# A change to a kernel

A Trainium2 kernel in Tile for eight cores. Each change is traced through the code before it is run; then its result is given, and at the end why.

## The inputs

From the reference program:

~~~python
D_MODEL = 2048
BATCH = 1
SEQ = 256
DEPTH = 1
EPS = 1e-6
CHUNK = 128
A_GROUPS = 8
A_WIDTH = 1024
A_GROUP_DIM = A_WIDTH // A_GROUPS
B_WIDTH = 1024
SHORT_CONV = 3
ATTN_HEADS = 8
ATTN_HEAD_DIM = 128
C_WIDTH = ATTN_HEADS * ATTN_HEAD_DIM
IDX_HEADS = 16
IDX_HEAD_DIM = 64
TOPK_MAX = 256
Q_BLOCK = 128
NUM_BUCKETS = 32
MAX_DISTANCE = 128
NEG_INF = -1e30
SECTION_SIZES = (
    A_WIDTH, A_WIDTH, A_WIDTH,
    B_WIDTH, B_WIDTH, B_WIDTH, B_WIDTH,
    C_WIDTH, C_WIDTH, C_WIDTH, C_WIDTH,
    IDX_HEADS * IDX_HEAD_DIM, IDX_HEAD_DIM, IDX_HEADS,
    D_MODEL, D_MODEL, D_MODEL,
)
IN_COLS = 18512
kernel_name = "hybrid_gated_sgu_shortconv_dsa"
_drawn_inputs = setup_float32
def setup_float32(seed: int = 0) -> dict:
    key = jax.random.key(0)
    ks = jax.random.split(key, 14)
    f32 = jnp.float32
    nrm = lambda k, shape, s: jax.random.normal(k, shape, f32) * s
    return {
        "x": nrm(ks[0], (BATCH, SEQ, D_MODEL), 1.0),
        "norm_g": 1.0 + nrm(ks[1], (DEPTH, D_MODEL), 0.02),
        "w_in": nrm(ks[2], (DEPTH, D_MODEL, IN_COLS), D_MODEL ** -0.5),
        "a_ws": nrm(ks[3], (DEPTH, A_GROUPS, CHUNK, CHUNK), CHUNK ** -0.5),
        "a_b": 1.0 + nrm(ks[4], (DEPTH, A_GROUPS, CHUNK), 0.1),
        "b_conv": nrm(ks[5], (DEPTH, SHORT_CONV, B_WIDTH), SHORT_CONV ** -0.5),
        "p_a": nrm(ks[6], (DEPTH, A_WIDTH, D_MODEL), A_WIDTH ** -0.5),
        "p_b": nrm(ks[7], (DEPTH, B_WIDTH, D_MODEL), B_WIDTH ** -0.5),
        "p_c": nrm(ks[8], (DEPTH, C_WIDTH, D_MODEL), C_WIDTH ** -0.5),
        "w_o": nrm(ks[9], (DEPTH, D_MODEL, D_MODEL), D_MODEL ** -0.5),
        "rel_bias": nrm(ks[10], (NUM_BUCKETS, ATTN_HEADS), 0.5),
        "final_g": 1.0 + nrm(ks[11], (D_MODEL,), 0.02),
    }
def setup_float32(seed=0):
    import zlib
    import numpy as np
    out = dict(_drawn_inputs(seed))
    spreads = {}
    factors = {'norm_g': 3.01, 'final_g': 8.444, 'a_b': 5.079, 'rel_bias': 4.338}
    for name, (base, spread) in spreads.items():
        noise = np.random.default_rng([zlib.crc32(name.encode()), seed]).standard_normal(out[name].shape)
        drawn = base * np.exp(spread * noise) if base else spread * noise
        out[name] = __import__('jax').numpy.asarray(drawn.astype(out[name].dtype))
    for name, factor in factors.items():
        out[name] = (out[name] * factor).astype(out[name].dtype)
    return out
def setup_inputs():
    return {k: jnp.asarray(v).astype(jnp.bfloat16) for k, v in setup_float32(0).items()}
~~~

## The kernel

This version passes the check below.

~~~python
import math
import ml_dtypes
import numpy as np
from concourse import bass, mybir
from concourse.libnrt import PhysicalAddress, get_dma_mask_from_physical, logical_to_physical_core_id
ALL = ("core_a", "core_b", "hbm")
BF = mybir.dt.bfloat16
F32 = mybir.dt.float32
ACT = mybir.ActivationFunctionType
ALU = mybir.AluOpType
AX = mybir.AxisListType
NEG = -1e30
GONE = -3e38
EVEN = (11264, 8192, 1024, 0, 2048, 6144)
ODD = (7168, 10240, 9216, 5120, 4096, 3072)
AHEAD = 9
EARLY = 20
LATE = 42
GATES = (12368, 14416, 16464)
def input_shard_spec():
    return {
        "a_ws": (None, ALL, None, None),
        "a_b": (None, ALL, None),
        "b_conv": (None, None, ALL),
        "p_a": (None, None, ALL),
        "p_b": (None, None, ALL),
        "p_c": (None, None, ALL),
        "w_o": (None, None, ALL),
        "rel_bias": (None, ALL),
        "final_g": (ALL,),
    }
def bf(a):
    return np.ascontiguousarray(np.asarray(a, dtype=np.float32).astype(ml_dtypes.bfloat16))
def bias_runs():
    n = 255 - np.arange(256)
    nf = np.maximum(n, 1).astype(np.float32)
    large = 16 + (np.log(nf / np.float32(16)) / np.float32(math.log(8.0)) * np.float32(16)).astype(np.int32)
    bucket = np.where(n < 16, n, np.minimum(large, 31))
    edges = [0] + [i for i in range(1, 256) if bucket[i] != bucket[i - 1]] + [256]
    return [(lo, hi, int(bucket[lo])) for lo, hi in zip(edges, edges[1:]) if bucket[lo] >= 16]
def consts():
    causal = np.where(np.arange(256)[None, :] <= np.arange(256)[:, None], 0.0, NEG)
    return bf(causal)
def send_pair(tc, cc, recv, src, dst):
    for arm in tc.SwitchCoreId([mybir.EngineType.Pool], n=128):
        base = arm.logical - arm.logical % 8
        me = arm.logical % 8
        phys = tuple(logical_to_physical_core_id(base + r, arm.node_id_4, trn_type="TRN2") for r in range(8))
        par = me & 1
        pa = PhysicalAddress.from_phys(phys[me ^ 1])
        m = get_dma_mask_from_physical(arm.pa.phys, phys[me ^ 1])
        cc.remote_dma_fused([bass.RemoteDMATransfer(dma_engine_mask=m, srcs=[src[:, 1 - par]], dsts=[bass.Dst(dst[:, par], rid=pa.rid, pnc=pa.pnc, write_sem=recv.sem)])])
    cc.wait_inc(recv, 16, acquire=[dst[:]])
class Stream:
    def __init__(self, nc, early, pool, sources, late):
        self.late = late
        self.early = early
        self.nc, self.pool, self.sources, self.tiles = nc, pool, sources, []
    def load(self, last):
        while len(self.tiles) <= min(last, len(self.sources) - 1):
            if len(self.tiles) < LATE:
                pool, name = (self.early, "e") if len(self.tiles) < EARLY else (self.pool, "w")
                t = pool.tile([128, 4, 256], BF, name=name)
            else:
                t = self.late.tile([128, 8, 256], BF, name=f"late{len(self.tiles) - LATE}")
            self.nc.sync.dma_start(out=t[:], in_=self.sources[len(self.tiles)])
            self.tiles.append(t)
    def get(self, i):
        self.load(i + (AHEAD if i >= EARLY else AHEAD - 3))
        return self.tiles[i]
def send_first(tc, cc, messages):
    for arm in tc.SwitchCoreId([mybir.EngineType.Pool], n=128):
        base = arm.logical - arm.logical % 8
        me = arm.logical % 8
        first = logical_to_physical_core_id(base, arm.node_id_4, trn_type="TRN2")
        pa = PhysicalAddress.from_phys(first)
        m = get_dma_mask_from_physical(arm.pa.phys, first)
        for recv, src, dst in messages:
            cc.remote_dma_fused([bass.RemoteDMATransfer(dma_engine_mask=m, srcs=[src], dsts=[bass.Dst(dst[:, me, 0:src.shape[1]], rid=pa.rid, pnc=pa.pnc, write_sem=recv.sem)])])
        if me == 0:
            for recv, src, dst in messages:
                cc.wait_inc(recv, 96, acquire=[dst[:]])
def kernel(tc, ins, outs):
    nc = tc.nc
    x, out = ins["x"][0], outs[0][0]
    w_in = ins["w_in"][0].rearrange("(k p) c -> p k c", p=128)
    causal_np = consts()
    causal_d = nc.inline_tensor(causal_np, name="causal_d")
    scratch = nc.dram_tensor("bias_rows", [23, 512], BF)
    with tc.sbuf_pool(name="sb", bufs=1) as sb, tc.sbuf_pool(name="we", bufs=7) as we, tc.sbuf_pool(name="wp", bufs=10) as wp, tc.sbuf_pool(name="lp", bufs=1) as lp, \
            tc.psum_pool(name="acc", bufs=3) as acc, tc.psum_pool(name="trp", bufs=2) as trp, tc.psum_pool(name="att", bufs=3) as att:
        def T(shape, dt, name):
            return sb.tile(shape, dt, name=name)
        rik = T([64, 8, 32], BF, "rik")
        rq = T([128, 8, 2, 32], BF, "rq")
        r1 = T([128, 2, 3, 256], BF, "r1")
        r2 = T([128, 2, 2, 256], BF, "r2")
        r3 = T([128, 2, 1, 256], BF, "r3")
        rk = T([80, 8, 32], F32, "rk")
        rmask = T([32, 8, 256], BF, "rmask")
        yall = [T([128, 8, 256], BF, f"yall{i}") for i in range(3)]
        mall = [T([128, 8, 128], BF, f"mall{i}") for i in range(4)]
        fin = [T([128, 8, 132], F32, f"fin{i}") for i in range(2)]
        fsq = T([128, 8, 3], F32, "fsq")
        g1 = T([128, 2, 3, 256], BF, "g1")
        g2 = T([128, 2, 2, 256], BF, "g2")
        g3 = T([128, 2, 1, 256], BF, "g3")
        wi_own = T([128, 2, 80], BF, "wi_own")
        xn = T([128, 4, 2, 512], BF, "xn")
        def load_x(eng, b):
            eng.dma_start(out=xn[:, b], in_=x[:, 512 * b:512 * b + 512].rearrange("(h p) c -> p h c", p=128))
        ident_t = T([128, 128], BF, "ident")
        ident = ident_t[:]
        rows = T([16, 128], BF, "rows")
        tapb = T([128, 3], BF, "tapb")
        load_x(nc.sync, 0)
        load_x(nc.scalar, 1)
        nc.scalar.dma_start(out=rows[:], in_=ins["norm_g"][0].rearrange("(k p) -> k p", p=128))
        nc.gpsimd.memset(ident, 0.0)
        nc.gpsimd.affine_select(out=ident, in_=ident, pattern=[[-1, 128]], compare_op=ALU.not_equal, fill=1.0, base=0, channel_multiplier=1)
        zeros = T([128, 512], BF, "zeros")
        nc.vector.memset(zeros[:], 0.0)
        frow = T([23, 512], BF, "frow")
        nc.vector.memset(frow[:, 256:512], NEG)
        warm = T([128, 8], F32, "warm")
        nc.vector.memset(warm[:], 0.0)
        nc.scalar.activation(out=warm[:, 0:1], in_=warm[:, 1:2], func=ACT.Tanh)
        pid = nc.sync.partition_id()
        par = pid % 2
        def pair_cols(j):
            return EVEN[j] + 128 * pid + par * (ODD[j] - EVEN[j] - 128)
        pieces = []
        for col in [pair_cols(j) for j in range(6)] + [g + 256 * pid for g in GATES]:
            pieces += [w_in[:, 4 * b:4 * b + 4, bass.ds(col, 256)] for b in range(4)]
        pieces[0:8] = [pieces[4 * n + b] for b in range(4) for n in range(2)]
        for name in ("p_a", "p_c", "p_b"):
            v = ins[name][0].rearrange("(r p) c -> p r c", p=128)
            pieces += [v[:, 4 * b:4 * b + 4, :] for b in range(2)]
        v = ins["w_o"][0].rearrange("(r p) c -> p r c", p=128)
        pieces += [v[:, 8 * b:8 * b + 8, :] for b in range(2)]
        st_ = Stream(nc, we, wp, pieces, lp)
        st_.load(1)
        load_x(nc.sync, 2)
        st_.load(3)
        load_x(nc.sync, 3)
        st_.load(4)
        rb = T([23, 32], BF, "rb")
        nc.sync.dma_start(out=rb[:], in_=ins["rel_bias"].rearrange("b o -> o b").to_broadcast([23, 32]))
        st_.load(5)
        nc.sync.dma_start(out=wi_own[:], in_=w_in[:, bass.ds(2 * pid, 2), 12288:12368])
        st_.load(6)
        fold = T([128, 128], BF, "fold")
        nc.vector.memset(fold[:], 0.0)
        with nc.allow_low_precision(reason="each sum has one term that is not zero"):
            nc.vector.tensor_reduce(out=fold[:, 0:32], in_=ident.rearrange("p (g j) -> p j g", g=4), axis=AX.X, op=ALU.add)
        for i in range(2):
            nc.vector.memset(fin[i][:], 0.0)
        nc.vector.memset(fin[0][:, 0, 130:131], 1e-6)
        nc.vector.memset(fsq[:], 0.0)
        nc.vector.memset(fsq[:, 0, 2:3], 1e-6)
        causal = T([32, 256], BF, "causal")
        ws = T([128, 128], BF, "ws")
        ab = T([128, 128], BF, "ab")
        with tc.manual_schedule(), tc.collective(replica_groups=[list(range(8))], shared_outs=[t[:] for t in (rik, rq, r1, r2, r3, rk, rmask, *yall, *mall, *fin, fsq)], sems=15) as cc:
            s = cc.sems
            def gather(dst, src, sem):
                cc.remote_dma_broadcast_einops(dst, src, remote_sem=sem, repeat="R p f -> S p R f")
                cc.wait_inc(sem, 16, acquire=[dst])
            ppid = nc.gpsimd.partition_id()
            idle = att.tile([128, 512], F32, name="at")
            for i in range(5):
                nc.tensor.matmul(idle[:], lhsT=zeros[:, 0:128], rhs=zeros[:], start=True, stop=True)
            mhalf = T([128, 2], F32, "mhalf")
            nc.gpsimd.memset(mhalf[:], -0.5)
            iwT = T([96, 32], F32, "iwT")
            iq = T([128, 2, 2, 4, 32], BF, "iq")
            for t in (iwT, iq):
                nc.gpsimd.memset(t[:], 0.0)
            xT = T([128, 16, 256], BF, "xT")
            ss = T([128, 2, 4], F32, "ss")
            junk = T([128, 512], BF, "junk")
            junk2 = T([128, 512], BF, "junk2")
            ps0, ps1 = [acc.tile([128, 2, 256], F32, name="ps") for _ in range(2)]
            def transposes(b):
                pool, name = ((trp, "tp"), (att, "at"))[b % 2]
                tiles = [pool.tile([128, 4, 256], BF, name=name) for _ in range(2)]
                for kk in range(4):
                    for h in range(2):
                        nc.tensor.transpose(tiles[kk % 2][:, kk // 2, 128 * h:128 * h + 128], xn[:, b, h, 128 * kk:128 * kk + 128], ident)
                return tiles
            def scaled(b, tiles):
                for kk in range(4):
                    k = 4 * b + kk
                    if kk % 2:
                        nc.scalar.activation(out=xT[:, k, :], in_=tiles[1][:, kk // 2, :], func=ACT.Copy, scale=gcol[:, k:k + 1])
                    else:
                        nc.vector.tensor_scalar(out=xT[:, k, :], in0=tiles[0][:, kk // 2, :], scalar1=gcol[:, k:k + 1], scalar2=None, op0=ALU.mult)
            def squares(b):
                nc.scalar.activation(out=junk[:], in_=xn[:, b, 0, :], func=ACT.Square, accum_out=ss[:, 0, b:b + 1])
                nc.vector.scalar_tensor_tensor(out=junk2[:], in0=xn[:, b, 1, :], scalar=1.0, in1=xn[:, b, 1, :], op0=ALU.mult, op1=ALU.mult, accum_out=ss[:, 1, b:b + 1])
            def part(ps, base, b, lo=0, hi=4):
                w = st_.get(base + b)
                for kk in range(lo, hi):
                    k = 4 * b + kk
                    for h in range(2):
                        nc.tensor.matmul(ps[:, h, :], lhsT=w[:, kk, 128 * h:128 * h + 128], rhs=xT[:, k, :], start=k == 0 and h == 0, stop=k == 15 and h == 1)
            t0 = transposes(0)
            gp = att.tile([128, 4, 256], BF, name="at")
            nc.tensor.transpose(gp[:, 0, 0:16], rows[0:16, :], ident[0:16, 0:16])
            gcol = T([128, 16], F32, "gcol")
            nc.vector.tensor_copy(out=gcol[:], in_=gp[:, 0, 0:16])
            scaled(0, t0)
            scaled(1, transposes(1))
            squares(0)
            squares(1)
            def both(b):
                part(ps0, b, b)
                part(ps1, b + 1, b)
            both(0)
            scaled(2, transposes(2))
            squares(2)
            both(1)
            squares(3)
            scaled(3, transposes(3))
            both(2)
            part(ps0, 3, 3, 0, 2)
            s2 = T([128, 2], F32, "s2")
            nc.vector.tensor_reduce(out=s2[:], in_=ss[:], axis=AX.X, op=ALU.add)
            nc.vector.tensor_scalar(out=s2[:], in0=s2[:], scalar1=1.0 / 2048, scalar2=1e-6, op0=ALU.mult, op1=ALU.add)
            rstd = T([128, 2], F32, "rstd")
            nc.gpsimd.tensor_tensor(out=rstd[:], in0=s2[:], in1=mhalf[:], op=ALU.pow)
            xk = T([128, 2, 256], BF, "xk")
            nc.gpsimd.tensor_copy(out=xk[:], in_=xT[:, bass.ds(ppid * 2, 2), :])
            xown = T([128, 2, 256], BF, "xown")
            nc.gpsimd.tensor_copy(out=xown[:], in_=xn[:, bass.ds(ppid // 2, 1), :, bass.ds((ppid % 2) * 256, 256)].rearrange("p o h c -> p (o h) c"))
            nc.sync.dma_start(out=causal[:], in_=causal_d[bass.ds(pid * 32, 32), :])
            nc.sync.dma_start(out=ws[:], in_=ins["a_ws"][0, 0])
            rep = T([128, 2, 32], F32, "rep")
            nc.vector.tensor_copy(out=rep[:], in_=rstd[:].unsqueeze(2).to_broadcast([128, 2, 32]))
            rept = T([128, 2, 32], F32, "rept")
            nc.vector.transpose(out=rept[:].rearrange("p h q -> p (h q)"), in_=rep[:].rearrange("p h q -> p (h q)"))
            rbc = T([128, 256], F32, "rbc")
            for a in range(4):
                row = rbc[0:32].rearrange("p (h a q) -> p h a q", h=2, a=4)[:, :, a, :]
                if a < 2:
                    nc.vector.tensor_copy(out=row, in_=rept[32 * a:32 * a + 32])
                else:
                    nc.scalar.activation(out=row, in_=rept[32 * a:32 * a + 32], func=ACT.Copy)
            nc.vector.tensor_copy(out=rbc[32:64], in_=rbc[0:32])
            nc.scalar.activation(out=rbc[64:96], in_=rbc[0:32], func=ACT.Copy)
            nc.vector.tensor_copy(out=rbc[96:128], in_=rbc[0:32])
            rbc2 = rbc[:].unsqueeze(1).to_broadcast([128, 2, 256])
            def evac(dst, ps):
                nc.vector.tensor_tensor(out=dst, in0=ps, in1=rbc2, op=ALU.mult)
            nc.sync.dma_start(out=tapb[:], in_=ins["b_conv"][0].rearrange("t c -> c t"))
            kp = att.tile([128, 512], F32, name="at")
            for k in range(2):
                nc.tensor.matmul(kp[0:80, 0:256], lhsT=wi_own[:, k, :], rhs=xk[:, k, :], start=k == 0, stop=k == 1)
            kpart = T([80, 256], F32, "kpart")
            nc.scalar.activation(out=kpart[:], in_=kp[0:80, 0:256], func=ACT.Copy)
            cc.remote_dma_broadcast_einops(rk[:], kpart[:], remote_sem=s[13], rearrange="R p (S q) -> S p R q")
            cc.wait_inc(s[13], 16, acquire=[rk[:]])
            part(ps0, 3, 3, 2, 4)
            evac(g1[:, :, 0, :], ps0[:])
            cc.remote_dma_broadcast_einops(rq[:], g1[:, :, 0, :], remote_sem=s[1], rearrange="R p h (S q) -> S p R h q")
            cc.wait_inc(s[1], 16, acquire=[rq[:]])
            part(ps1, 4, 3)
            evac(g1[:, :, 1, :], ps1[:])
            def section(base):
                ps = acc.tile([128, 2, 256], F32, name="ps")
                for b in range(4):
                    part(ps, base, b)
                return ps
            ps2 = acc.tile([128, 2, 256], F32, name="ps")
            def part2(b):
                w = st_.get(8 + b)
                for kk in range(4):
                    k = 4 * b + kk
                    for t in range(2):
                        nc.tensor.matmul(ps2[:, t, :], lhsT=xT[:, k, 128 * t:128 * t + 128], rhs=w[:, kk, :], start=k == 0 and t == 0, stop=k == 15 and t == 1)
            part2(0)
            part2(1)
            iko = T([64, 32], BF, "iko")
            with nc.allow_low_precision(reason="the sums of eight float32 terms are rounded once"):
                nc.vector.tensor_reduce(out=iko[:], in_=rk[0:64].rearrange("p r q -> p q r"), axis=AX.X, op=ALU.add)
                nc.vector.tensor_reduce(out=iwT[64:80, :], in_=rk[64:80].rearrange("p r q -> p q r"), axis=AX.X, op=ALU.add)
            gather(rik[:], iko[:], s[0])
            for lo, hi, bucket in bias_runs():
                nc.gpsimd.tensor_copy(out=frow[:, lo:hi], in_=rb[:, bucket:bucket + 1].to_broadcast([23, hi - lo]))
            nc.gpsimd.tensor_copy(out=frow[:, 240:256], in_=rb[:, 15::-1])
            wsm = T([128, 128], BF, "wsm")
            nc.gpsimd.affine_select(out=wsm[:], in_=ws[:], pattern=[[-1, 128]], compare_op=ALU.is_ge, fill=0.0, base=0, channel_multiplier=1)
            part2(2)
            iwt = T([32, 32], F32, "iwt")
            nc.vector.transpose(out=iwt[:], in_=iwT[64:96, :])
            hw = T([128, 4], F32, "hw")
            for a in range(4):
                nc.vector.tensor_copy(out=hw[32 * a:32 * a + 32, :], in_=iwt[:, 4 * a:4 * a + 4])
            part2(3)
            for t in range(2):
                nc.scalar.activation(out=g1[:, :, 2, 128 * t:128 * t + 128], in_=ps2[:, t, :].rearrange("p (h c) -> p h c", h=2), func=ACT.Copy, scale=rstd[:, t:t + 1])
            send_pair(tc, cc, s[2], g1, r1)
            nc.gpsimd.tensor_copy(out=r1[:, bass.ds(ppid % 2, 1)], in_=g1[:, bass.ds(ppid % 2, 1)])
            bias = T([128, 256], BF, "bias")
            masked = [T([128, 128], BF, "masked0"), T([128, 256], BF, "masked1")]
            ikT = T([128, 256], BF, "ikT")
            for t in range(2):
                nc.vector.tensor_tensor(out=ikT[64 * t:64 * t + 64, :], in0=rik[:].rearrange("p r f -> p (r f)"), in1=rbc[0:64, :], op=ALU.mult)
            for t in range(2):
                half = slice(64 * t, 64 * t + 64)
                nc.vector.tensor_copy(out=iq[half, t], in_=rq[half, 0:8:2].rearrange("p r h q -> p h r q"))
            relu = T([128, 4, 256], BF, "relu")
            ps3 = acc.tile([128, 2, 256], F32, name="ps")
            part(ps3, 12, 0)
            part(ps3, 12, 1, 0, 2)
            for t in range(2):
                rs = att.tile([128, 512], F32, name="at")
                for h in range(2):
                    nc.tensor.matmul(rs[:, 256 * h:256 * h + 256], lhsT=iq[:, t, h].rearrange("p r q -> p (r q)"), rhs=ikT[:], start=True, stop=True)
                nc.scalar.activation(out=relu[:, t::2, :], in_=rs[:].rearrange("p (a b) -> p a b", a=2), func=ACT.Relu)
            heads = [T([128, 256], F32, f"heads{g}") for g in range(3)] + [T([128, 256], BF, "heads3")]
            for n, g in enumerate((0, 2, 1, 3)):
                if n == 0:
                    nc.vector.tensor_scalar(out=heads[0][:], in0=relu[:, g, :], scalar1=hw[:, g:g + 1], scalar2=None, op0=ALU.mult)
                else:
                    nc.vector.scalar_tensor_tensor(out=heads[n][:], in0=relu[:, g, :], scalar=hw[:, g:g + 1], in1=heads[n - 1][:], op0=ALU.mult, op1=ALU.add)
            part(ps3, 12, 1, 2, 4)
            nc.sync.dma_start(out=scratch[:, :], in_=frow[:])
            tp = trp.tile([128, 4, 256], BF, name="tp")
            nc.tensor.transpose(tp[:, 0, 0:128], wsm[:], ident)
            taps = T([128, 3], F32, "taps")
            nc.gpsimd.tensor_copy(out=taps[:], in_=tapb[:])
            wsT = T([128, 128], BF, "wsT")
            nc.scalar.activation(out=wsT[:], in_=tp[:, 0, 0:128], func=ACT.Copy)
            nc.scalar.dma_start(out=ab[:], in_=ins["a_b"][0].to_broadcast([128, 128]))
            part(ps3, 12, 2)
            part(ps3, 12, 3, 0, 3)
            qT, kT, cz, cv, av = r1[:, 1, 0, :], r1[:, 0, 1, :], r1[:, 1, 1, :], r1[:, 1, 2, :], r1[:, 0, 2, :]
            sps = att.tile([128, 512], F32, name="at")
            nc.tensor.matmul(sps[:, 0:128], lhsT=qT[:, 0:128], rhs=kT[:, 0:128], start=True, stop=True)
            nc.tensor.matmul(sps[:, 128:384], lhsT=qT[:, 128:256], rhs=kT, start=True, stop=True)
            mp = att.tile([128, 512], F32, name="at")
            for n in range(2):
                nc.tensor.matmul(mp[:, 128 * n:128 * n + 128], lhsT=av[:, 128 * n:128 * n + 128], rhs=wsT[:], start=True, stop=True)
            sp = att.tile([128, 512], F32, name="at")
            nc.tensor.matmul(sp[:, 0:256], lhsT=fold[:], rhs=heads[3][:], start=True, stop=True)
            score = T([32, 256], F32, "score")
            nc.vector.tensor_tensor(out=score[:], in0=sp[0:32, 0:256], in1=causal[:], op=ALU.add)
            part(ps3, 12, 3, 3, 4)
            top = T([32, 8], F32, "top")
            for i in range(8):
                nc.vector.max(out=top[:], in_=score[:])
                nc.vector.match_replace(out=score[:], in_to_replace=top[:], in_values=score[:], imm_value=GONE)
                if i == 4:
                    evac(g2[:, :, 0, :], ps3[:])
            mask = T([32, 256], BF, "mask")
            nc.vector.tensor_scalar(out=mask[:], in0=score[:], scalar1=-2e38, scalar2=NEG, op0=ALU.is_gt, op1=ALU.mult)
            gather(rmask[:], mask[:], s[4])
            def silu2(z, name):
                t = T([128, 256], BF, "t" + name)
                nc.scalar.activation(out=t[:], in_=z, func=ACT.Tanh, scale=0.5)
                o = T([128, 256], BF, "s" + name)
                nc.vector.scalar_tensor_tensor(out=o[:], in0=t[:], scalar=1.0, in1=z, op0=ALU.add, op1=ALU.mult)
                return o
            sz = silu2(cz, "c")
            mix = T([128, 2, 128], F32, "mix")
            nc.vector.tensor_tensor(out=mix[:], in0=mp[:, 0:256].rearrange("p (n t) -> p n t", n=2), in1=ab[:].unsqueeze(1).to_broadcast([128, 2, 128]), op=ALU.add)
            ps4 = acc.tile([128, 2, 256], F32, name="ps")
            part(ps4, 16, 0)
            part(ps4, 16, 1)
            nc.sync.dma_start(out=bias[:], in_=bass.AP(scratch, 127, [[504, 16], [511, 8], [1, 256]]))
            part(ps4, 16, 2)
            part(ps4, 16, 3)
            evac(g2[:, :, 1, :], ps4[:])
            send_pair(tc, cc, s[3], g2, r2)
            nc.gpsimd.tensor_copy(out=r2[:, bass.ds(ppid % 2, 1)], in_=g2[:, bass.ds(ppid % 2, 1)])
            au, az, bx, bcg = r2[:, 0, 0, :], r2[:, 0, 1, :], r2[:, 1, 0, :], r2[:, 1, 1, :]
            bz, bbg = r3[:, 0, 0, :], r3[:, 1, 0, :]
            cx = T([128, 258], F32, "cx")
            nc.gpsimd.memset(cx[:, 0:2], 0.0)
            nc.gpsimd.tensor_tensor(out=cx[:, 2:258], in0=bcg, in1=bx, op=ALU.mult)
            ps5 = section(20)
            lg = T([128, 384], F32, "lg")
            nmx = T([128, 2], F32, "nmx")
            sm = T([128, 2], F32, "sm")
            pr = T([128, 384], BF, "pr")
            pn = T([128, 384], BF, "pn")
            HALVES = ((0, 128), (128, 256))
            def mask_rows(h, a):
                own = slice(32 * a, 32 * a + 32)
                lo = 128 * (1 - h)
                n = HALVES[h][1]
                nc.vector.tensor_tensor(out=masked[h][own, :], in0=bias[own, lo:lo + n], in1=rmask[:, a + 4 * h, 0:n], op=ALU.add)
            def logits(h):
                lo, n = HALVES[h]
                nc.vector.scalar_tensor_tensor(out=lg[:, lo:lo + n], in0=sps[:, lo:lo + n], scalar=128 ** -0.5, in1=masked[h][:], op0=ALU.mult, op1=ALU.add)
            def exps(h):
                lo, n = HALVES[h]
                nc.vector.tensor_reduce(out=nmx[:, h:h + 1], in_=lg[:, lo:lo + n], axis=AX.X, op=ALU.max, negate=True)
                nc.scalar.activation(out=pr[:, lo:lo + n], in_=lg[:, lo:lo + n], func=ACT.Exp, bias=nmx[:, h:h + 1], accum_out=sm[:, h:h + 1])
            for a in range(4):
                mask_rows(0, a)
            logits(0)
            mask_rows(1, 0)
            mask_rows(1, 1)
            exps(0)
            mask_rows(1, 2)
            mask_rows(1, 3)
            logits(1)
            exps(1)
            evac(g3[:, :, 0, :], ps5[:])
            send_pair(tc, cc, s[6], g3, r3)
            nc.gpsimd.tensor_copy(out=r3[:, bass.ds(ppid % 2, 1)], in_=g3[:, bass.ds(ppid % 2, 1)])
            nc.vector.reciprocal(out=sm[:], in_=sm[:])
            sa = silu2(az, "a")
            for h, (lo, n) in enumerate(HALVES):
                nc.scalar.activation(out=pn[:, lo:lo + n], in_=pr[:, lo:lo + n], func=ACT.Copy, scale=sm[:, h:h + 1])
            nc.vector.tensor_tensor(out=sa[:], in0=sa[:], in1=au, op=ALU.mult)
            ya = T([128, 256], BF, "ya")
            nc.vector.tensor_tensor(out=ya[:], in0=mix[:].rearrange("p n t -> p (n t)"), in1=sa[:], op=ALU.mult)
            cc.remote_dma_broadcast_einops(yall[0][:], ya[:], remote_sem=s[5], repeat="R p f -> S p R f")
            cv1 = T([128, 256], F32, "cv1")
            nc.scalar.activation(out=cv1[:], in_=cx[:, 0:256], func=ACT.Copy, scale=taps[:, 0:1])
            tg = [None] * 3
            def gate(i, ps):
                if i < 2:
                    gf = lp.tile([128, 8, 256], BF, name=f"late{i}")[:, 0:4].bitcast(F32).rearrange("p (a b) c -> p a (b c)", a=2)
                else:
                    gf = T([128, 2, 256], F32, f"gf{i}")[:]
                evac(gf, ps[:])
                tg[i] = T([128, 2, 256], BF, f"tg{i}")
                nc.scalar.activation(out=tg[i][:], in_=gf, func=ACT.Tanh, scale=0.5)
            psg = section(24)
            psh = acc.tile([128, 2, 256], F32, name="ps")
            part(psh, 28, 0)
            part(psh, 28, 1)
            part(psh, 28, 2, 0, 2)
            tp = trp.tile([128, 4, 256], BF, name="tp")
            tpf = tp[:].rearrange("p a b -> p (a b)")
            for i in range(3):
                nc.tensor.transpose(tpf[:, 128 * i:128 * i + 128], pn[:, 128 * i:128 * i + 128], ident)
            part(psh, 28, 2, 2, 4)
            part(psh, 28, 3, 0, 1)
            pT = T([128, 384], BF, "pT")
            nc.vector.tensor_copy(out=pT[:], in_=tpf[:, 0:384])
            op = att.tile([128, 512], F32, name="at")
            nc.tensor.matmul(op[:, 0:128], lhsT=cv[:, 0:128], rhs=pT[:, 0:128], start=True, stop=True)
            nc.tensor.matmul(op[:, 128:256], lhsT=cv[:, 0:128], rhs=pT[:, 128:256], start=True, stop=False)
            nc.tensor.matmul(op[:, 128:256], lhsT=cv[:, 128:256], rhs=pT[:, 256:384], start=False, stop=True)
            def tap(i):
                nc.vector.scalar_tensor_tensor(out=cv1[:], in0=cx[:, i:i + 256], scalar=taps[:, i:i + 1], in1=cv1[:], op0=ALU.mult, op1=ALU.add)
            tap(1)
            tap(2)
            yc = T([128, 256], BF, "yc")
            nc.vector.tensor_tensor(out=yc[:], in0=op[:, 0:256], in1=sz[:], op=ALU.mult)
            cc.remote_dma_broadcast_einops(yall[2][:], yc[:], remote_sem=s[5], repeat="R p f -> S p R f")
            cc.wait_inc(s[5], 32, acquire=[yall[0][:], yall[2][:]])
            sb_ = silu2(bz, "b")
            nc.vector.tensor_tensor(out=sb_[:], in0=sb_[:], in1=bbg, op=ALU.mult)
            yb = T([128, 256], BF, "yb")
            nc.vector.tensor_tensor(out=yb[:], in0=cv1[:], in1=sb_[:], op=ALU.mult)
            gather(yall[1][:], yb[:], s[12])
            gate(0, psg)
            part(psh, 28, 3, 1, 4)
            gate(1, psh)
            gate(2, section(32))
            nc.scalar.activation(out=warm[:, 2:3], in_=tg[2][:, 0, 0:1], func=ACT.Sqrt, scale=0.0)
            x4 = T([128, 256], BF, "x4")
            nc.gpsimd.tensor_scalar(out=x4[:], in0=xown[:, 1, :], scalar1=4.0, scalar2=None, op0=ALU.mult)
            fg = T([128, 256], BF, "fg")
            nc.scalar.dma_start(out=fg[:], in_=ins["final_g"][:].unsqueeze(0).to_broadcast([128, 256]))
            terms = {}
            def project(h, t, n):
                i = (0, 2, 1)[n]
                tok = slice(128 * h, 128 * h + 128)
                ps = acc.tile([128, 2, 256], F32, name="ps") if n == 0 else att.tile([128, 2, 256], F32, name="at")
                for r in range(8):
                    w = st_.get(36 + 2 * n + r // 4)
                    nc.tensor.matmul(ps[:, 0, 0:128], lhsT=w[:, r % 4, 128 * t:128 * t + 128], rhs=yall[i][:, r, tok], start=r == 0, stop=r == 7)
                term = T([128, 128], F32, f"term{h}{t}{i}")
                nc.vector.scalar_tensor_tensor(out=term[:], in0=tg[i][:, t, tok], scalar=1.0, in1=ps[:, 0, 0:128], op0=ALU.add, op1=ALU.mult)
                if n == 1:
                    nc.vector.tensor_tensor(out=term[:], in0=terms[h, t][:], in1=term[:], op=ALU.add)
                if n < 2:
                    terms[h, t] = term
                    return
                mT = T([128, 128], BF, f"mT{h}{t}")
                nc.vector.tensor_tensor(out=mT[:], in0=terms[h, t][:], in1=term[:], op=ALU.add)
                recv = s[8 + t] if h else s[7]
                cc.remote_dma_broadcast_einops(mall[2 * h + t][:], mT[:], remote_sem=recv, repeat="R p f -> S p R f")
                if h:
                    cc.wait_inc(recv, 16, acquire=[mall[2 + t][:]])
                elif t:
                    cc.wait_inc(recv, 32, acquire=[mall[0][:], mall[1][:]])
            for h, t, n in [(0, t, n) for t in range(2) for n in range(2)] + [(0, 0, 2), (0, 1, 2)] + [(1, t, n) for t in range(2) for n in range(3)]:
                project(h, t, n)
            for h in range(2):
                msg = T([128, 132], F32, f"msg{h}")
                body = msg[:, 0:128].bitcast(BF)
                sums = T([128, 2], F32, "sums") if h else msg[:, 128:130]
                edge = 160
                for i, c in enumerate((slice(0, edge), slice(edge, 256))):
                    po = acc.tile([128, 2, 256], F32, name="ps")
                    pc = po[:, 0, c]
                    last = h == 1 and i == 1
                    if last:
                        nc.tensor.matmul(pc, lhsT=ident, rhs=x4[:, c], start=True, stop=False)
                    for t in range(2):
                        for r in range(8):
                            w = st_.get(LATE + r // 4).rearrange("p (r t) c -> p r t c", t=2)
                            nc.tensor.matmul(pc, lhsT=mall[2 * h + t][:, r, :], rhs=w[:, r % 4, t, c], start=not last and t == 0 and r == 0, stop=t == 1 and r == 7)
                    squared = T([128, c.stop - c.start], BF, f"squared{h}{i}")
                    if last:
                        nc.scalar.activation(out=squared[:], in_=pc, func=ACT.Square, scale=0.25 * 2048 ** -0.5, accum_out=sums[:, i:i + 1])
                        nc.vector.scalar_tensor_tensor(out=body[:, c], in0=pc, scalar=0.25, in1=fg[:, c], op0=ALU.mult, op1=ALU.mult)
                    else:
                        res = T([128, c.stop - c.start], F32, f"res{h}{i}")
                        nc.vector.scalar_tensor_tensor(out=res[:], in0=pc, scalar=0.25, in1=xown[:, h, c], op0=ALU.mult, op1=ALU.add)
                        nc.scalar.activation(out=squared[:], in_=res[:], func=ACT.Square, scale=2048 ** -0.5, accum_out=sums[:, i:i + 1])
                        nc.vector.tensor_tensor(out=body[:, c], in0=res[:], in1=fg[:, c], op=ALU.mult)
                send_first(tc, cc, [(s[10], msg[:, 0:130], fin[0])] if h == 0 else [(s[11], sums[:], fsq), (s[14], msg[:, 0:128], fin[1])])
            for h in range(2):
                st = T([128, 1], F32, f"st{h}")
                nc.vector.tensor_reduce(out=st[:], in_=fsq[:] if h else fin[0][:, :, 128:131], axis=AX.XY, op=ALU.add)
                nc.vector.reciprocal(out=st[:], in_=st[:])
                nc.scalar.activation(out=st[:], in_=st[:], func=ACT.Sqrt)
                o = T([128, 8, 256], BF, f"o{h}")
                for lo, hi in ((0, 2), (2, 4), (4, 8)):
                    nc.vector.tensor_scalar(out=o[:, lo:hi], in0=fin[h][:, lo:hi, 0:128].bitcast(BF), scalar1=st[:], scalar2=None, op0=ALU.mult)
                    nc.sync.dma_start(out=out[128 * h:128 * h + 128, 256 * lo:256 * hi], in_=o[:, lo:hi, :].rearrange("p r f -> p (r f)"))
~~~

## The check

Each version is built for the chip and then run in the instruction-level simulator with its race detector on. The run must end, and the outputs must be finite and agree with the reference within bounds. A version can fail by a data race, a semaphore race, a deadlock, NaN or inf, wrong values, a read of memory that it has not written, or a refusal by the build. The simulator fills memory that was never written with NaN and refuses most reads of bytes that still belong to an earlier tile. Tile gives a tile its slot at its first write; tiles of one tag take their slots in the order in which the code first writes them, while other ready work may be reordered; a deadlock over slots is found when the kernel is built. The race detector takes semaphore waits and drains, with what follows from them, as order. Queue order serves between TensorE's matmuls and transposes, except in the row-tile case below; on another engine it does not order a compute instruction's write after an earlier compute instruction's read, whatever the distance. It also counts as data races, when nothing orders them, two engines on one PSUM bank and 32-partition quadrant, reads included; two matmuls from different row tiles of one tiling mode into one bank and quadrant; and two Pool instructions in which different Q7 cores both read or both write the same 16 partitions, the cores being counted from each operand's start partition. A wait on an engine's compute instruction covers its earlier compute instructions. Most reads of SBUF or PSUM bytes last written under another tensor's name are refused, padding included.

## Change 1, to the kernel above

~~~diff
--- before.py
+++ after.py
@@ -111,11 +111,11 @@
             eng.dma_start(out=xn[:, b], in_=x[:, 512 * b:512 * b + 512].rearrange("(h p) c -> p h c", p=128))
         ident_t = T([128, 128], BF, "ident")
         ident = ident_t[:]
-        rows = T([16, 128], BF, "rows")
+        rows = T([32, 128], BF, "rows")
         tapb = T([128, 3], BF, "tapb")
         load_x(nc.sync, 0)
         load_x(nc.scalar, 1)
-        nc.scalar.dma_start(out=rows[:], in_=ins["norm_g"][0].rearrange("(k p) -> k p", p=128))
+        nc.scalar.dma_start(out=rows[:].rearrange("(a k) p -> a k p", a=2), in_=ins["norm_g"][0].rearrange("(k p) -> k p", p=128).unsqueeze(0).to_broadcast([2, 16, 128]))
         nc.gpsimd.memset(ident, 0.0)
         nc.gpsimd.affine_select(out=ident, in_=ident, pattern=[[-1, 128]], compare_op=ALU.not_equal, fill=1.0, base=0, channel_multiplier=1)
         zeros = T([128, 512], BF, "zeros")
@@ -205,10 +205,15 @@
                     for h in range(2):
                         nc.tensor.matmul(ps[:, h, :], lhsT=w[:, kk, 128 * h:128 * h + 128], rhs=xT[:, k, :], start=k == 0 and h == 0, stop=k == 15 and h == 1)
             t0 = transposes(0)
-            gp = att.tile([128, 4, 256], BF, name="at")
-            nc.tensor.transpose(gp[:, 0, 0:16], rows[0:16, :], ident[0:16, 0:16])
+            cols = T([32, 128], BF, "cols")
+            nc.vector.transpose(out=cols[:], in_=rows[:])
             gcol = T([128, 16], F32, "gcol")
-            nc.vector.tensor_copy(out=gcol[:], in_=gp[:, 0, 0:16])
+            for b in range(4):
+                part_ = gcol[32 * b:32 * b + 32, :]
+                if b % 2:
+                    nc.scalar.activation(out=part_, in_=cols[:, 32 * b:32 * b + 16], func=ACT.Copy)
+                else:
+                    nc.vector.tensor_copy(out=part_, in_=cols[:, 32 * b:32 * b + 16])
             scaled(0, t0)
             scaled(1, transposes(1))
             squares(0)
~~~

### Trace

1. The hunks, in order.
   - `rows` grows from [16, 128] to [32, 128] BF in pool `sb` (bufs=1); 256 bytes per partition either way.
   - The norm_g load on the scalar queue now writes 32 partitions through a view "(a k) p -> a k p", with a=2, from a source broadcast to [2, 16, 128].
   - The PSUM tile `gp` (tag "at", pool `att`, bufs=3), its TensorE transpose and one VectorE copy out of PSUM go away.
   - A new SBUF tile `cols` [32, 128] BF is written by `nc.vector.transpose`.
   - `gcol` [128, 16] F32 is filled by four copies, blocks b=0 and 2 on VectorE, b=1 and 3 on ScalarE.
   - No semaphore is named in these lines.

2. Space. `cols` adds 256 bytes per partition, and the `rows` slot is reserved on all partitions anyway. The growth is small, so no sum is needed. Neither name `cols` nor `part_` collides with another: `part_` is a Python variable, distinct from the function `part`. Inside `kernel`, `b` is reused as a loop variable of the function body; `transposes(b)`, `scaled(b, ...)`, `squares(b)` and `both(b)` take their own parameter, and `pieces` comprehensions were evaluated earlier. Nothing reads the leaked `b`.

3. The DMA's destination: does the view step partitions in a later dim? `rows[:].rearrange("(a k) p -> a k p", a=2)` on an SBUF tile gives dims a: step 16 partitions, count 2; k: step one partition, count 16; p: step 1, count 128. The first dim walks partitions 0 and 16, and the second dim steps whole partitions. The Trainium skill's DMA page (DMA: Bandwidth & Descriptors) names exactly this form, an SBUF-side pattern whose non-leading dim steps whole partitions, with `(k p) f -> p k f` as its example. It says that such a DMA builds and runs but mis-addresses: the partition comes from dim 0 only and later steps are applied inside that partition's row.

4. Does some merging rescue it? The destination's a and k dims are contiguous in flat order: 2 × 16 rows equals one combined dim of 32 partitions, so taken flat the destination alone could be collapsed to [32, 128]. The source cannot: its a step is 0 and its k step is 128 elements, so source dims remain [0,2],[128,16],[1,128]. If the builder balances each side by itself, the destination collapses to 32 partitions with 128 elements and the transfer is a linear walk of 4096 elements on each side, in the same order (a, k, p). If the destination is kept three-dimensional, the chip would mis-address it as the skill describes. The printed lines do not show which form is emitted. The kernel's own `nc.sync.dma_start(out=bias[:], in_=bass.AP(scratch, 127, [[504, 16], [511, 8], [1, 256]]))` writes a plain two-dim SBUF destination from a three-dim DRAM source, so shapes on the two sides need not be equal there; it shows that differing dims are accepted, not that an uncollapsed one is corrected.

5. What a simulator sees. The skill's account is of the silicon: "Builds and runs, but mis-addresses". A model that follows flat indexing fills all 32 rows: rows k and 16+k hold norm_g[128k : 128k+128]. A model that follows the chip writes k≥1 for a=0 past the tile row of partition 0, leaving partitions 1 to 15 and 17 to 31 of `rows` unwritten. Then the transpose would read unwritten bytes. This stays open on the emission; the destination's mergeable dims favour the flat result.

6. The VectorE transpose. Input [32, 128] BF, output [32, 128] BF. The VectorE page says the transpose works as independent 32×32 blocks. For block b, cols[i, 32b + j] = rows[j, 32b + i]. With j<16 that is norm_g[128j + 32b + i]. The dtypes match on both sides and both dims are multiples of 32. The existing `nc.vector.transpose(out=rept..., in_=rep...)` on [128, 64] uses blocks in place in the same way: it is followed by reads of `rept[32a:32a+32]` by (h, q), consistent with in-place blocks. Here the input has one block row and four block columns, each staying at its own column offset.

7. The needed gcol: the old transpose gave gcol[p, k] = rows[k, p] = norm_g[128k + p]. The new copy for block b: gcol[32b + i, k] = cols[i, 32b + k] for k in 0..15. By step 6 that is norm_g[128k + 32b + i]. With p = 32b + i they agree: b=0 covers p 0..31, b=1 p 32..63, b=3 p 96..127 (columns 96..111). Columns 16..31 of each block carry the duplicate rows and are not read; they only need to be written, which the second DMA copy does. Values are exact.

8. Partition shifts. Each copy reads partitions 0 to 31 and writes 32b to 32b+31. Is a cross-quadrant move legal? The passing code does it: `nc.vector.tensor_copy(out=rbc[32:64], in_=rbc[0:32])` and `nc.scalar.activation(out=rbc[64:96], in_=rbc[0:32], func=ACT.Copy)`. Each operand starts at a multiple of 32. The VectorE hang rule needs two SBUF tensor inputs in different quadrants; these copies have one.

9. Ordering. `gcol` has two writers on disjoint partitions, and `scaled(0, t0)` reads the full column as a per-partition scalar on both engines. Tile tracks the dependencies and emits the waits, ScalarE's scale on VectorE's blocks and the reverse; `manual_schedule` is also around, and the passing code has the same mixture in `rbc`: written by both engines and then read by VectorE in `evac`. The `rows` load is on the scalar DMA queue with its own dependency to the transpose.

10. The removed `gp`. Tag "at" had the order: idle, gp, transposes(1) two tiles, transposes(3) two tiles, kp, and so on. Now transposes(1) takes slots 2 and 3 beside idle in bufs=3. `idle` is released after its five matmuls; no later read of it exists. One less claimant loosens the rotation. PSUM has 8 banks, 3+2+3, each tile at most 2 KiB ([128,4,256] BF = 2048 bytes). No cycle arises, since every later tile is read by `scaled` or the like before its slot is needed, and TensorE loses one instruction waiting on the rows load.

11. ACT.Copy in ScalarE: Copy sits in every table set, and out F32 from BF in SBUF is legal. The `ident[0:16, 0:16]` read disappears without harm to others, and `rows` has no other reader.

12. Weighing. Values, ranges, partition starts and slots close. The riskiest new access is the two-level partition destination of the norm_g load; its dims run contiguously across the 32 rows, so flat order agrees with the source's broadcast order, and `cols[:, 32 * b:32 * b + 16]` then reads only defined values. A mis-addressed destination would appear as unwritten bytes read by the transpose. The forecast is a pass, with that doubt.

Verdict before the run: it passes the check (chance of passing: 72 in 100).

### Result

The version read memory that it had not written, or went out of bounds.

~~~text
concourse.bass_interp.WorkerFailure: Worker process crashed during simulation: 1 (exit code 1), 2 (exit code 1), 3 (exit code 1), 4 (exit code 1), 5 (exit code 1), 6 (exit code 1), 7 (exit code 1), 8 (exit code 1)
Worker 1 raised ValueError: rows_138: access pattern [[2048, 2], [1, 2048]] at element offset 0, with 2-byte elements, spans bytes [0, 4096) of each partition, counted from the tensor's first byte there, but the tensor's bytes there are [0, 256). On trn2 a run past the end does not wrap into the next partition: it lands on whatever is allocated after the tensor in the same one. Keep the access inside the tensor, or allocate one tensor that covers the whole range
(The other workers' errors are in this exception's `raised`, and on stderr.)
~~~

## Trying a fix

Steps 3 and 5 of the trace found this. The emitted pattern on rows_138, [[2048, 2], [1, 2048]], steps 16 partitions in dim 0 and merges k and p into one run of 2048 elements, 4096 bytes, against the 256 bytes that `rows` holds in a partition. Two plain loads cure it.

~~~diff
--- before.py
+++ after.py
@@ -116,5 +116,6 @@
         load_x(nc.sync, 0)
         load_x(nc.scalar, 1)
-        nc.scalar.dma_start(out=rows[:].rearrange("(a k) p -> a k p", a=2), in_=ins["norm_g"][0].rearrange("(k p) -> k p", p=128).unsqueeze(0).to_broadcast([2, 16, 128]))
+        for a in range(2):
+            nc.scalar.dma_start(out=rows[16 * a:16 * a + 16, :], in_=ins["norm_g"][0].rearrange("(k p) -> k p", p=128))
         nc.gpsimd.memset(ident, 0.0)
         nc.gpsimd.affine_select(out=ident, in_=ident, pattern=[[-1, 128]], compare_op=ALU.not_equal, fill=1.0, base=0, channel_multiplier=1)
~~~

Each load now has 16 partitions in dim 0 and 128 elements in its row, the form of the passing load, and together they write all 32 rows that the transpose reads. The transpose, the four copies and the partition starts stay as traced in steps 6 to 8. What is new is one more DMA on the scalar queue to disjoint partitions. The remaining doubt is a second fault behind the first, in the [32, 128] transpose. Chance of passing: 85 in 100.

The patched version passed the check.

The run confirms that two plain loads, each with the partition in dim 0, pass the check; the patched version was not run on a chip. The patch cures the fault and keeps the VectorE transpose and the four copies. It gives up the single broadcast load for two DMAs. Of "Steps 3 and 5 of the trace found this", step 5 gave it only as one branch and favoured "the flat result".

## Why change 1 failed

The deciding rule is the Trainium skill's, on its DMA page: the partition comes from dim 0 alone, and later steps stay inside that partition's row. Before the change the destination was plain `rows[:]`, whose dim 0 is the partition. A chip would go wrong as well: by that page such a DMA builds, runs and lands in unrelated SBUF bytes, measured on trn2. This kernel was not run there.

The trace in hindsight. Step 3 had the right rule. Steps 4 and 5 went astray together: "If the builder balances each side by itself, the destination collapses to 32 partitions" and "the destination's mergeable dims favour the flat result". Step 4 left the emitted form open, step 5 then favoured a merge of a into the rows, unchecked, and step 12 carried the doubt to a pass. The merge that happened was of k and p, which leaves the span inside the partition, 4096 bytes, as long as it would be without any merge. Step 4 also erred on the source: k and p are contiguous in `norm_g`, so its [128, 16] and [1, 128] need not remain apart but can merge into [1, 2048]. The view as written already has the form that the DMA page warns of, so the rule called for a failure forecast.

Step 10 holds: `gp` was the second "at" tile, so without it `transposes(1)` takes the second and third first writes. The patched version keeps that removal and passes. Step 5 also expected the transpose to read unwritten bytes; the refusal named the out-of-row access pattern itself.

To carry over. When a DMA's SBUF side is a rearranged view, write out its [step, count] pairs: if a dim after the first steps a whole number of the tile's rows, or a run is longer than the row, treat it as running past the row's end in the same partition, and do not count on a merge to save it. A destination walked through a DGE shape register is exempt.
